# A change to a kernel

A Trainium2 kernel in raw Bass. Each change is traced through the code before it is run; then its result is given, and at the end why.

## The inputs

From the reference program:

~~~python
D_MODEL = 1024
BATCH = 1
SEQ = 1024
DEPTH = 2
POOL_WINDOWS = (2, 4, 8, 16)
POOL_GROUPS = len(POOL_WINDOWS)
POOL_WIDTH = D_MODEL // 2
POOL_GROUP_DIM = POOL_WIDTH // POOL_GROUPS
DIFF_HEADS = 4
DIFF_WIDTH = D_MODEL - POOL_WIDTH
DIFF_VDIM = DIFF_WIDTH // DIFF_HEADS
DIFF_QKDIM = DIFF_VDIM // 2
AB_IN = POOL_WIDTH + 3 * DIFF_WIDTH
Q_BLOCK = 128
ROPE_THETA = 10000.0
MLSTM_HEADS = 4
MLSTM_V_WIDTH = D_MODEL
MLSTM_VDIM = MLSTM_V_WIDTH // MLSTM_HEADS
MLSTM_QKDIM = MLSTM_VDIM // 2
MLSTM_QK_WIDTH = MLSTM_HEADS * MLSTM_QKDIM
MLSTM_IN = 2 * MLSTM_QK_WIDTH + 2 * MLSTM_V_WIDTH + 2 * MLSTM_HEADS
MLSTM_CONV = 4
MLSTM_CHUNK = 64
D_FF = 2816
FFN_CONV = 3
N_EVEN = (DEPTH + 1) // 2
N_ODD = DEPTH // 2
RMS_EPS = 1e-6
NEG_INF = -1e30
kernel_name = 'hybrid_pool_diffattn_mlstm_convffn'
~~~

The reference program's inputs, by name, type and shape:

~~~text
x: float32 [1, 1024, 1024]
positions: int32 [1, 1024]
ab_norm_g: float32 [1, 1024]
ab_w_in: float32 [1, 1024, 2048]
pool_w: float32 [1, 4, 128, 128]
pool_scale: float32 [1, 512]
q_norm_g: float32 [1, 64]
k_norm_g: float32 [1, 64]
lambda_q1: float32 [1, 64]
lambda_k1: float32 [1, 64]
lambda_q2: float32 [1, 64]
lambda_k2: float32 [1, 64]
subln_g: float32 [1, 128]
ab_w_out: float32 [1, 1024, 1024]
ml_norm_g: float32 [1, 1024]
ml_w_in: float32 [1, 1024, 3080]
ml_conv_w: float32 [1, 4, 1024]
ml_conv_b: float32 [1, 1024]
ml_gate_b: float32 [1, 8]
ml_out_norm_g: float32 [1, 1024]
ml_w_out: float32 [1, 1024, 1024]
ffn_norm_g: float32 [2, 1024]
ffn_w_up: float32 [2, 1024, 5632]
ffn_conv_w: float32 [2, 3, 5632]
ffn_conv_b: float32 [2, 5632]
ffn_w_down: float32 [2, 2816, 1024]
~~~

## The kernel

This version passes the check below. Parts that the changes do not touch are left out, as marked.

~~~python
import math
from contextlib import ExitStack
import concourse.bass as bass
from concourse import mybir
import numpy as np
F32 = mybir.dt.float32
F32R = mybir.dt.float32r
I32 = mybir.dt.int32
ALU = mybir.AluOpType
ACT = mybir.ActivationFunctionType
AX = mybir.AxisListType.X
P = 128
D = 1024
S = 1024
KC = D // P
TB = S // P
HALF = 512
HEADS = 4
QKD = 64
# ... lines 20 to 57 left out
N_CB = 1 + HEADS
def program(nc, x_in, pos_in, wall, pool_w, params, lam4, consts, invf, scratch, out):
    with ExitStack() as ctx:
# ... lines 61 to 91 left out
        cst = small("consts", N_CB * P)
        ones = small("ones", P)
        selq = small("sel_q", 2)
# ... lines 95 to 104 left out
        qz = at("q_raw", [P, S], F32, r_res)
# ... lines 106 to 109 left out
        sqq = at("q_squares", [P, S], F32, r_res + 3 * K4)
        sqk = at("k_squares", [P, S], F32, r_res + 4 * K4)
        on = at("o_normed", [P, TB, P], F32, r_res + 4 * K4)
        vz = at("v_raw", [P, S], F32, r_res + 4 * K4)
        wc = at("w_combined", [P, S], F32, r_res + 5 * K4)
        cosT = at("cos", [P, S], F32, r_res + 6 * K4)
        sinT = at("sin", [P, S], F32, r_res + 7 * K4)
        wT = at("w_T", [P, 2, HALF], F32, r_m1)
# ... lines 118 to 123 left out
        ang = at("angle", [P, S], F32, r_b + 9 * K4)
        turn = at("turns", [P, S], F32, r_b + 10 * K4)
        turni = at("turns_int", [P, S], I32, r_b + 11 * K4)
        red = at("angle_reduced", [P, S], F32, r_b + 12 * K4)
# ... lines 128 to 134 left out
        lamp = at("lam_products", [P, 2 * QKD], F32, r_b + 15 * K4)
        lams = small("lam_sums", 4)
# ... lines 137 to 147 left out
        pj = ctx.enter_context(nc.psum_tensor("pj", [P, 2, S], F32))
        dn = ctx.enter_context(nc.psum_tensor("dn", [P, 2, S], F32))
        sc = dn[:, :, :].rearrange("p a s -> p (a s)")
        xt = pj[:, 1, 0:HALF]
        po = pj[:, 1, HALF:HALF + P]
        ojunk = pj[:, 1, HALF + P:HALF + 2 * P]
        def cb(i, rows=P):
            return cst[0:rows, i * P:(i + 1) * P]
# ... lines 156 to 158 left out
        def sem(name):
            return ctx.enter_context(nc.semaphore(name))
# ... lines 161 to 167 left out
        k_sum = sem("k_sum")
# ... lines 169 to 171 left out
        xt_free = sem("xt_free")
        w_ready = sem("w_ready")
        tile_done = sem("tile_done")
# ... lines 175 to 180 stand in the diff
        s_resload = [[sem(f"s_resload{l}_{c}") for c in range(KC)] for l in range(2)]
        dve_chain = sem("dve_chain")
        xt_hi = [sem(f"xt_hi{p}") for p in range(4)]
# ... lines 184 to 187 left out
        stat_act = [sem(f"stat_act{p}") for p in range(4)]
# ... lines 189 to 202 left out
        half_job = {}
        def half(*key):
# ... lines 205 to 212 stand in the diff
                half(*key)
        for key in (("u", 0), ("u", 1), ("PW", 0), ("u", 2), ("PW", 1), ("u", 3), ("PW", 2), ("PW", 3)):
            for t in range(2):
                half(*key, t)
# ... lines 217 to 222 left out
        def pe_take(pe, j):
            if j >= 2:
                pe.wait_ge(pj_free[j % 2], j // 2)
# ... lines 226 to 242 stand in the diff
            t, part = divmod(u, 4)
            key = (kind, g, t)
            if u == 0:
                pe.wait_ge(w_ready, n + 1)
            o = half_take(pe, key) if part == 0 else bank(key)
            wsl = n % W_RING
            for k in (2 * part, 2 * part + 1):
                a, b = whi[:, wsl, k * P:(k + 1) * P], wlo[:, wsl, k * P:(k + 1) * P]
                for m, (w, x) in enumerate([(a, X[0]), (a, X[1]), (b, X[0])]):
                    ins = pe.matmul(o, w, x[:, k, t * HALF:(t + 1) * HALF],
                                    start=(k == 0 and m == 0), stop=(k == KC - 1 and m == 2))
            if u == 3:
                ins.then_inc(first_half, 1)
            elif u == 7:
                ins.then_inc(tile_done, 1)
        def pe_group(pe, n, j, X, k, first, last, hi_sem=None, lo_sem=None, landed=None):
# ... lines 259 to 267 left out
            prods = [(a, X[0]), (a, X[1]), (b, X[0])]
            for m, (w, x) in enumerate(prods):
                for t in range(2):
                    ins = pe.matmul(o[:, t * HALF:(t + 1) * HALF], w, x[:, k, t * HALF:(t + 1) * HALF],
# ... lines 272 to 274 left out
        def pe_tile(pe, n, j, X, ready=None, order=range(KC)):
            for q, k in enumerate(order):
                if ready:
                    pe_group(pe, n, j, X, k, q == 0, q == KC - 1, ready[0], ready[1], q + 1)
                else:
                    pe_group(pe, n, j, X, k, q == 0, q == KC - 1)
        def pe_stat(pe, ph, stage):
            if stage == 0:
                pe.wait_ge(norm_acc[ph], KC - 1)
                for i in range(TB):
                    ins = pe.matmul(dn[:, 0, i * P:(i + 1) * P], ssum[:, i * P:(i + 1) * P], ones[:, :], start=True, stop=True)
            else:
                pe.wait_ge(stat_act[ph], 2)
                for i in range(TB):
                    ins = pe.transpose(dn[:, 0, i * P:(i + 1) * P], sqt[:, i * P:(i + 1) * P], ident)
            ins.then_inc(stat_pe[ph], 1)
        def act_stat(act, ph):
            act.wait_ge(stat_pe[ph], 1)
            sums = dn[:, 0, :].rearrange("p (i a) -> p i a", i=TB)[:, :, 0]
            act.activation(std[:, 0:TB], sums, ACT.Sqrt, bias=epsc[:, 0:1], scale=1.0 / D).then_inc(stat_act[ph], 1)
            act.wait_ge(stat_dve[ph], 1)
            src = rstd[:, 0:TB].rearrange("p (i a) -> p i a", a=1).to_broadcast([P, TB, P])
            act.activation(sqt[:, :].rearrange("p (i a) -> p i a", i=TB), src, ACT.Copy).then_inc(stat_act[ph], 1)
            act.wait_ge(stat_pe[ph], 2)
            act.activation(rbc[:, :], dn[:, 0, :], ACT.Copy).then_inc(stat_act[ph], 1)
        def dve_stat(dve, ph):
            dve.wait_ge(stat_act[ph], 1)
            dve.reciprocal(rstd[:, 0:TB], std[:, 0:TB]).then_inc(stat_dve[ph], 1)
        def act_norm(act, ph, c, X, src, ready, value):
            act_norm_high(act, ph, c, X, src, ready, value)
            act_norm_square(act, ph, c, src)
        def act_norm_high(act, ph, c, X, src, ready, value):
            act.wait_ge(ready, value)
            act.activation(X[0][:, c, :], src, ACT.Copy, scale=pc(PC_NORM + ph * KC + c)).then_inc(xt_hi[ph], 1)
        def act_norm_square(act, ph, c, src):
            if c == 0:
                act.activation(ssum[:, :], src, ACT.Square).then_inc(norm_sq[ph], 1)
            else:
                if c > 1:
                    act.wait_ge(norm_acc[ph], c - 1)
                act.activation(sqt[:, :], src, ACT.Square).then_inc(norm_sq[ph], 1)
        def dve_norm(dve, ph, c, X, src):
            dve.wait_ge(xt_hi[ph], c + 1)
            dve.scalar_tensor_tensor(X[1][:, c, :], src, pc(PC_NORM + ph * KC + c), X[0][:, c, :].bitcast(F32),
                                     ALU.mult, ALU.subtract).then_inc(xt_lo[ph], 1)
        def pool_norm(pool, ph, c):
# ... lines 321 to 323 left out
            pool.tensor_tensor(ssum[:, :], ssum[:, :], sqt[:, :], ALU.add).then_inc(norm_acc[ph], 1)
# ... lines 325 to 337 left out
        o_std = sem("o_std")
        o_rstd = sem("o_rstd")
# ... lines 340 to 349 stand in the diff
        s_pwt = sem("s_pwt")
        set_dve = sem("set_dve")
# ... lines 352 to 354 left out
        def n_groups(i):
            return 1 if i < 4 else 2
        xt_use = {}
# ... lines 358 to 376 stand in the diff
        def xt_filled(eng, key):
            eng.wait_ge(xt_full, xt_use[key] + 1)
        def sc_at(i, c):
            return 2 * HALF * (i % 2) + HALF * c if i < 4 else 2 * HALF * c
# ... lines 381 to 388 stand in the diff
            if m == 0 and g:
                act.wait_ge(st_dve, g)
            act.activation(std[:, 16 * m:16 * m + 16], xt[:, 0:16], ACT.Copy).then_inc(xt_free, 1)
        def act_root_stat(act, g):
            act.wait_ge(xt_free, xt_use["ST", g, 1] + 1)
# ... lines 394 to 399 left out
        def act_wide(act, g):
# ... lines 401 to 405 left out
            src = rstd[:, r:r + 16].rearrange("p (i a) -> p i a", a=1).to_broadcast([P, 16, QKD])
            act.activation(rkb[:, :].rearrange("p (i a) -> p i a", i=16), src, ACT.Copy).then_inc(wide, 1)
        def pe_KB(pe, g, t):
            key = ("KB", g, t)
            pe.wait_ge(wide, g + 1)
            o = half_take(pe, key)
            for i in range(4):
                ins = pe.transpose(o[:, i * P:(i + 1) * P], rkb[:, (4 * t + i) * P:(4 * t + i + 1) * P], ident)
            ins.then_inc(kb_pe, 1)
        def dve_KB(dve, g, t):
            key = ("KB", g, t)
            dve.wait_ge(kb_pe, 2 * g + t + 1)
            dve.wait_ge(k_sum, g + 1)
            dst = kf[:, g % 2, t * HALF:(t + 1) * HALF]
            half_done(dve.tensor_tensor(dst, dst, bank(key), ALU.mult), key)
        def roped_k(eng, g):
            half_evacuated(eng, ("KB", g, 0))
# ... lines 423 to 434 stand in the diff
                                               ALU.mult, ALU.mult))
        def dve_rope_sum(dve, g, m):
            dst = (qf, kf)[m][:, g % 2, :]
            dve.tensor_tensor(dst, dst, (qr, kr)[m][:, :], ALU.add).then_inc((roped, k_sum)[m], 1)
        def sp_turn(sp, g, m):
            src, dst = ((qz, qr), (kz, kr))[m]
            if g == 0 and m:
                sp.wait_ge(k0_free, 1)
# ... lines 443 to 452 stand in the diff
                b = a ^ 1
                sp.dma_start(dst[32 * a:32 * a + 32, :], src[32 * b:32 * b + 32, :]).then_inc((q_rot, k_rot)[m], 16)
        def pe_VT(pe, g, t):
            key = ("VT", g, t)
            half_evacuated(pe, ("v", g, t))
# ... lines 458 to 461 left out
        def act_VT(act, g, t):
            key = ("VT", g, t)
# ... lines 464 to 466 left out
            half_done(act.activation(vtok[:, g % 2, t * HALF:(t + 1) * HALF], bank(key), ACT.Copy), key)
        def tile0(kind, g):
            return 3 * g + ("q", "k", "v").index(kind)
        def dve_evac0(dve, kind, g, t):
            key = (kind, g, t)
            dst = {"q": qz, "k": kz, "v": vz}[kind]
            if t == 0:
                dve.wait_ge(first_half, first_halves[kind, g])
            else:
                dve.wait_ge(tile_done, tile0(kind, g) + 1)
            if t == 0 and g:
                if kind == "q":
                    dve.wait_ge(q_rot, 64 * g)
                if kind == "k":
                    dve.wait_ge(k_rot, 64 * g)
            if kind == "v" and t == 0:
                xt_filled(dve, ("ST", g, 1))
            half_done(dve.tensor_tensor(dst[:, t * HALF:(t + 1) * HALF], bank(key), rbc[:, t * HALF:(t + 1) * HALF], ALU.mult), key)
        first_halves = {}
        for key in [("v", 0)] + [(kind, g) for g in range(1, HEADS) for kind in "qkv"] + [("u", t) for t in range(POOL_G)]:
            first_halves[key] = len(first_halves) + 1
        def dve_evac_first(dve):
            dve.wait_ge(stat_act[0], 3)
            dve.wait_ge(tile_done, 1)
            for t in range(2):
                half_done(dve.tensor_tensor(qz[:, t * HALF:(t + 1) * HALF], bank(("q", 0, t)), rbc[:, t * HALF:(t + 1) * HALF],
                                            ALU.mult), ("q", 0, t))
            dve.wait_ge(tile_done, 2)
            dve.tensor_tensor(kz[:, :], pj[:, 1, :], rbc[:, :], ALU.mult).then_inc(k0_free, 1)
        def act_sq0(act, kind, g):
            if kind == "q":
                half_evacuated(act, ("q", g, 0))
# ... lines 499 to 505 stand in the diff
                    half_evacuated(act, ("k", g, 1))
                else:
# ... lines 508 to 512 left out
                dst, src = sqk, kz
            act.activation(dst[:, :], src[:, :], ACT.Square).then_inc(qk_sq, 1)
        def pe_scores(pe, h, i):
            a = TB * h + i
# ... lines 517 to 524 stand in the diff
            width = P * (i + 1)
            for t in range(0, width, HALF):
                e = min(width, t + HALF)
# ... lines 528 to 531 left out
        def pe_T(pe, h, i, g):
# ... lines 533 to 535 left out
            xt_take(pe, ("T", h, i, g))
            for b in range(4 * g, min(4 * g + 4, i + 1)):
                ins = pe.transpose(xt[:, (b % 4) * P:(b % 4 + 1) * P], wc[:, b * P:(b + 1) * P], ident)
            ins.then_inc(xt_full, 1)
        def pe_PV(pe, h, i):
            a = TB * h + i
            if i == 0:
                half_evacuated(pe, ("VT", h, 0))
            if i == 4:
                half_evacuated(pe, ("VT", h, 1))
            pe.wait_ge(xt_free, xt_use["T", h, i, n_groups(i) - 1] + 1)
# ... lines 547 to 553 left out
        def pe_OT_half(pe, h, t):
# ... lines 555 to 558 left out
            for i in range(4):
                ins = pe.transpose(xt[:, i * P:(i + 1) * P], on[:, 4 * t + i, :], ident)
            ins.then_inc(xt_full, 1)
        def act_OT_half(act, h, t):
            key = ("OT", h, t)
            xt_filled(act, key)
            act.activation(cat0[:, POOL_G + h, t * HALF:(t + 1) * HALF], xt, ACT.Copy, scale=sub8[:, 0:1]).then_inc(xt_free, 1)
        def pe_OT_last(pe):
            h = HEADS - 1
            pe.wait_ge(o_norm, HEADS)
            half_evacuated(pe, ("PW", POOL_G - 1, 0))
            half_evacuated(pe, ("PW", POOL_G - 1, 1))
# ... lines 571 to 578 left out
        def pe_PW(pe, t):
# ... lines 580 to 583 left out
            for half in range(2):
                o = half_take(pe, ("PW", t, half))
                pe.matmul(o, pwt[:, g * P:(g + 1) * P], prr[:, half * HALF:(half + 1) * HALF], start=True, stop=True).then_inc(pw_done, 1)
        def act_PW(act, t):
            g = pool_group(t)
            for half in range(2):
                act.wait_ge(pw_done, 2 * t + half + 1)
                half_done(act.activation(cat0[:, g, half * HALF:(half + 1) * HALF], bank(("PW", t, half)), ACT.Copy,
                                         scale=pc(PC_POOL + g)), ("PW", t, half))
        def dve_pool(dve, t, part):
            n, w = 3 * HEADS + t, WINDOWS[pool_group(t)]
            if part < 2:
# ... lines 596 to 599 left out
                if t == 0 and part == 0:
                    roped_k(dve, HEADS - 1)
                    xt_filled(dve, ("ST", HEADS - 1, 1))
# ... lines 603 to 605 left out
                at0 = part * HALF
                if t and part == 0:
                    dve.wait_ge(pool_r, t)
                half_done(dve.tensor_tensor(pu[:, PAD + at0:PAD + at0 + HALF], bank(("u", t, part)), rbc[:, at0:at0 + HALF], ALU.mult),
# ... lines 610 to 612 left out
                half_evacuated(dve, ("u", t, 0))
                half_evacuated(dve, ("u", t, 1))
            src, lag, m = pu, 1, 0
            while lag < w:
                if (lag > 2) == (part == 2):
                    link(dve, dve.tensor_tensor(ps[m][:, PAD:], src[:, PAD:], src[:, PAD - lag:PAD + S - lag], ALU.add))
                src, lag, m = ps[m], 2 * lag, 1 - m
            if part == 1:
                return
            if t:
                dve.wait_ge(pw_done, 2 * t)
# ... lines 624 to 660 stand in the diff
                last = h == HEADS - 1
                def group(G):
                    t, u = divmod(G, KC)
                    if last:
                        pe_unit(pe, 3 * HEADS + t, "u", t, u, X)
                        if G in PW_AT:
                            pe_PW(pe, PW_AT.index(G))
                    else:
                        pe_unit(pe, 3 * (h + 1) + t, "qkv"[t], h + 1, u, X)
                        if G == 9:
                            pe_stat_qk(pe, h + 1, 0)
# ... lines 672 to 678 stand in the diff
                    if i == TB - 1 and not last:
                        pe_KB(pe, h + 1, 1)
                    for G in between:
# ... lines 682 to 684 left out
                    for G in middle:
                        group(G)
                    if i and n_groups(i - 1) == 2:
                        pe_T(pe, h, i - 1, 1)
                    if h and i in (OT_STEP, OT_STEP + 1):
                        pe_OT_half(pe, h - 1, i - OT_STEP)
                    for G in after:
# ... lines 692 to 698 stand in the diff
                pe_T(pe, h, TB - 1, 0)
                if not last:
# ... lines 701 to 706 left out
        def act_exp(act, h, i, c):
# ... lines 708 to 712 left out
            width, at0 = P * (i + 1), sc_at(i, c)
            act.activation(pr[:, c, 0:width], sc[:, at0:at0 + width], ACT.Exp, bias=nmax[:, r:r + 1], scale=-1.0,
                           accum_out=rsum[:, r:r + 1]).then_inc(exp_done, 1)
        def act_copyT(act, h, i, g):
            a = TB * h + i
            idx = groups_before(a) + g
            xt_filled(act, ("T", h, i, g))
# ... lines 720 to 725 left out
            act.activation(wT[:, idx % 2, 0:width], xt[:, 0:width], ACT.Copy).then_inc(xt_free, 1)
# ... lines 727 to 751 left out
        def act_mixer0(act):
# ... lines 753 to 759 left out
            act.wait_ge(s_const, 16 * N_CONST)
            act.activation(ang[:, :], posi[:, :], ACT.Copy, scale=invc[:, 0:1]).then_inc(turn_in, 1)
# ... lines 762 to 768 stand in the diff
            act.activation(cosT[:, :], redc[:, :], ACT.Sin, bias=halfpi[:, 0:1], scale=-1.0).then_inc(tabs, 1)
            act_sq0(act, "q", 0)
            act_sq0(act, "k", 0)
            act_copy_stat(act, 0, 0)
# ... lines 773 to 779 stand in the diff
            for h in range(HEADS):
                last = h == HEADS - 1
                if last:
                    roped_k(act, HEADS - 1)
                    xt_filled(act, ("ST", HEADS - 1, 1))
                    act.dma_start(pwt[:, :], pool_w).then_inc(s_pwt, 16)
                def extras(G):
# ... lines 787 to 796 left out
                        if G == 19:
                            act_wide(act, h + 1)
# ... lines 799 to 805 stand in the diff
                    if i:
                        act_copyT(act, h, i - 1, 0)
# ... lines 808 to 810 left out
                    for G in middle:
                        extras(G)
                    if i and n_groups(i - 1) == 2:
                        act_copyT(act, h, i - 1, 1)
                    if h and i in (OT_STEP, OT_STEP + 1):
                        act_OT_half(act, h - 1, i - OT_STEP)
                    for G in after:
# ... lines 818 to 824 stand in the diff
                act_copyT(act, h, TB - 1, 0)
                if not last:
# ... lines 827 to 835 left out
        def dve_mask(dve, h, i):
            a, at0 = TB * h + i, sc_at(i, 0)
            apart = sc_at(i, 1) - at0
            dve.wait_ge(scores_done, a + 1)
            both = sc[:, at0:at0 + 2 * apart].rearrange("p (c t) -> p c t", c=2)[:, :, i * P:(i + 1) * P]
            mask = cb(CB_MASK_QK).rearrange("p (a t) -> p a t", a=1).to_broadcast([P, 2, P])
            dve.tensor_tensor(both, both, mask, ALU.add).then_inc(masked, 1)
        def dve_max(dve, h, i, c):
            a, at0 = TB * h + i, sc_at(i, c)
            r, col = 2 * (a % 2) + c, 32 * (h % 2) + 2 * i + c
            dve.wait_ge(masked, a + 1)
            s = sc[:, at0:at0 + P * (i + 1)]
            dve.tensor_scalar(s, s, rstd[:, col:col + 1], None, ALU.mult, ALU.min,
                              accum_out=nmax[:, r:r + 1]).then_inc(maxed, 1)
        def dve_combine(dve, h, i):
# ... lines 851 to 856 left out
            if a:
                hb, ib = divmod(a - 1, TB)
                xt_filled(dve, ("T", hb, ib, n_groups(ib) - 1))
            dve.scalar_tensor_tensor(wc[:, 0:width], pr[:, 1, 0:width], beta[:, a % 2:a % 2 + 1], pr[:, 0, 0:width],
                                     ALU.mult, ALU.add).then_inc(combined, 1)
        def dve_turns_off(dve):
            two_pi = 2 * math.pi
            c1 = 6.28125
            c2 = round((two_pi - c1) * 2 ** 20) / 2 ** 20
# ... lines 866 to 871 stand in the diff
            for cmp, edge, by in ((ALU.is_gt, math.pi, -two_pi), (ALU.is_lt, -math.pi, two_pi)):
# ... lines 873 to 885 stand in the diff
            link(dve, dve.tensor_scalar(nlam[:, :], nlam[:, :], -LAM_INIT, None, ALU.add))
        def act_cats0(act, which):
# ... lines 888 to 896 left out
        def dve_mixer0(dve):
# ... lines 898 to 900 left out
            link(dve, dve.memset(selq[:, :], 0.0))
            link(dve, dve.memset(selq[0:QKD, 0:1], 1.0))
            dve.memset(selq[QKD:P, 1:2], 1.0).then_inc(set_dve, 1)
# ... lines 904 to 913 left out
            for c in range(KC):
                dve_norm(dve, 0, c, XA, xin[:, c, :])
                if c:
                    dve.wait_ge(norm_sq[0], c + 1)
                    if c > 1:
# ... lines 919 to 940 stand in the diff
                    if last:
                        if G % KC == 3:
# ... lines 943 to 951 left out
                    if G % 4 == 3:
                        dve_evac0(dve, "qkv"[G // KC], g, G % KC // 4)
                    if G == 9:
                        dve_turned(dve, g, 0)
                    if G == 10:
                        dve_straight(dve, g, 0)
# ... lines 958 to 961 left out
                    if G == 18:
                        dve_straight(dve, g, 1)
# ... lines 964 to 975 stand in the diff
                        extras(G)
                    if i == 0 and h:
                        dve_tail(dve, h - 1)
                    for G in middle:
                        extras(G)
# ... lines 981 to 987 stand in the diff
            dve_cats0(dve, range(EARLY0 // 2, EARLY0))
        ORDER0 = (4, 5, 6, 3, 2, 1, 0, 7)
        EARLY0 = 5
        def cat_ready0(eng, c):
            if c < POOL_G:
                half_evacuated(eng, ("PW", POOL_G - 1 - c, 0))
                half_evacuated(eng, ("PW", POOL_G - 1 - c, 1))
            elif c < KC - 1:
                eng.wait_ge(xt_free, xt_use["OT", c - POOL_G, 1] + 1)
            else:
                evacuated(eng, jobs["OT", HEADS - 1])
        def act_cat(act, l, c, X, src):
            act.activation(X[0][:, c, :], src, ACT.Copy).then_inc(cat_hi[l], 1)
        def dve_cat(dve, l, q, c, X, src):
            dve.wait_ge(cat_hi[l], q + 1)
            dve.tensor_tensor(X[1][:, c, :], src, X[0][:, c, :].bitcast(F32), ALU.subtract).then_inc(cat_lo[l], 1)
        def pe_out_group(pe, l, X, order, d, q):
            ready = (cat_hi[l], cat_lo[l], q + 1) if d == 0 else ()
            pe_group(pe, (T_OUT0, T_OUT1)[l] + d, jobs[f"out{l}", d], X, order[q], q == 0, q == KC - 1, *ready)
        def pe_out(pe, l, X, order, begun, early, before_last, given=0):
# ... lines 1008 to 1012 left out
            for d, q in first[given:] + [(d, q) for d in range(begun) for q in range(early, KC)]:
                if (d, q) == first[-2]:
                    before_last(pe)
                pe_out_group(pe, l, X, order, d, q)
            for d in range(begun, KC):
                pe_tile(pe, base + d, jobs[f"out{l}", d], X, None, order)
        def act_out_norm(act, l, X):
            for d in range(KC):
                j = jobs[f"out{l}", d]
                act_norm(act, 2 * l + 1, d, X, res[:, d, :], pj_free[j % 2], j // 2 + 1)
        def dve_out(dve, l, X):
            base = (T_OUT0, T_OUT1)[l]
            for d in range(KC):
# ... lines 1026 to 1028 left out
                dve.tensor_tensor(res[:, d, :], pj[:, j % 2, :], res[:, d, :], ALU.add).then_inc(pj_free[j % 2], 1)
                evacuated(dve, j)
                dve_norm(dve, 2 * l + 1, d, X, res[:, d, :])
# ... lines 1032 to 1038 left out
        SH = 8
        PAIRS = FP - 2
        DN_FULL = (4 * PAIRS + 4, 2 * PAIRS)
        class Ffn:
            def __init__(self, l):
                self.l = l
                self.X = (XB, XA)[l]
# ... lines 1046 to 1057 left out
            def n_down(self, p, half):
                return 6 * p + (self.T0 + 8 + half)
# ... lines 1060 to 1065 left out
        def pe_up(pe, f, p, s, e, m, stage=None, ready=False):
# ... lines 1067 to 1072 left out
            for k in range(KC):
# ... lines 1074 to 1076 left out
                prods = [(whi, f.X[0]), (whi, f.X[1]), (wlo, f.X[0])]
                for q, (w, x) in enumerate(prods):
                    for t in range(2):
                        ins = pe.matmul(o[:, t * HALF:(t + 1) * HALF], w[:, wsl, k * P:(k + 1) * P],
                                        x[:, k, t * HALF:(t + 1) * HALF], start=(k == 0 and q == 0), stop=(k == KC - 1 and q == 2))
                if stage and k in stage:
                    pe_stat(pe, 2 * f.l + 1, stage[k])
            ins.then_inc(tile_done, 1)
        def pe_down(pe, f, p, s):
            pe.wait_ge(act_lo[f.l], 2 * p + 2)
            for half in range(2):
                n, wsl = f.n_down(p, half), f.n_down(s, half) % W_RING
                pe.wait_ge(w_ready, n + 1)
                for c in range(KC // 2):
                    d = KC // 2 * half + c
# ... lines 1092 to 1094 left out
                    for e in range(2):
                        at0 = HALF * e + P * c
# ... lines 1097 to 1125 left out
        def pe_quad(pe, f, d, inner):
# ... lines 1127 to 1135 left out
            for i in inner:
                pe.wait_ge(act_lo[f.l], 2 * PAIRS + i + 1)
                at0 = HALF * (d % 2) + P * i
# ... lines 1139 to 1167 left out
        def dve_tap(dve, f, p, e, m, q):
# ... lines 1169 to 1176 left out
            dve.scalar_tensor_tensor(y[:, :], h[:, SH - lag:SH - lag + S], f.tap(j, m, q), y[:, :],
                                     ALU.mult, ALU.add).then_inc(taps[f.l], 1)
# ... lines 1179 to 1207 left out
        def dve_share(dve, f, p, d):
            half, c = divmod(d, KC // 2)
# ... lines 1210 to 1212 left out
            else:
                dve.wait_ge(tile_done, f.n_down(p, half) + 1)
# ... lines 1215 to 1217 left out
            dve.tensor_tensor(res[:, d, :], dn[:, d % 2, :], res[:, d, :], ALU.add).then_inc(dn_free[d % 2], 1)
        def dve_quad_share(dve, f, d):
# ... lines 1220 to 1226 left out
            dve.tensor_tensor(res[:, d, :], quad_out(f, d), res[:, d, :], ALU.add).then_inc(free, 1)
# ... lines 1228 to 1232 left out
        def dve_ffn(dve, l):
# ... lines 1234 to 1239 left out
            dve.wait_ge(stat_act[2 * l + 1], 3)
# ... lines 1241 to 1290 left out
        for kind in ("q", "k", "v0", "v1"):
# ... lines 1292 to 1365 left out
        st = dn[:, 0, 0:P]
        numb = [dn[:, 0, HALF:HALF + VW], dn[:, 1, 0:VW]]
        dc = dn[:, 1, HALF:HALF + VW]
        ax_free = [sem(f"ax_free{i}") for i in range(2)]
        axj = {}
        for h in range(HEADS):
            if h == 0:
                for key in (("COLS", 0), ("KT", 0)):
                    axj[key] = len(axj)
            for key in (("HT0", h), ("HT1", h)):
# ... lines 1376 to 1382 stand in the diff
        q_scaled = sem("q_scaled")
        m_scaled = sem("m_scaled")
# ... lines 1385 to 1406 left out
        def ax_take(pe, key):
# ... lines 1408 to 1410 left out
            return dn[:, j % 2, :]
        def ax_full(eng, key):
            eng.wait_ge(ax_pe, axj[key] + 1)
            return dn[:, axj[key] % 2, :]
        def ax_done(ins, key):
            ins.then_inc(ax_free[axj[key] % 2], 1)
        def ax_evacuated(eng, key):
            eng.wait_ge(ax_free[axj[key] % 2], axj[key] // 2 + 1)
# ... lines 1419 to 1433 left out
        def pe_cols(pe):
            o = ax_take(pe, ("COLS", 0))
            pe.wait_ge(stat_act[2], 3)
# ... lines 1437 to 1449 left out
        def pe_turn(pe, key, src):
            o = ax_take(pe, key)
            for i in range(TB):
                ins = pe.transpose(o[:, i * P:(i + 1) * P], src(i), ident)
# ... lines 1454 to 1518 left out
        LEAD = (4, 0, 0, 4)
        def chunk_fill(h, c):
            per = 2 if h == HEADS - 1 else 3
            at0 = LEAD[h] + per * c
# ... lines 1523 to 1529 stand in the diff
                pe_mix1_group(pe, "q", 0, k)
                if k == 3:
                    pe_stat(pe, 2, 1)
# ... lines 1533 to 1569 left out
        def pe_HT(pe, h):
            pe.wait_ge(hn_done, h + 1)
            for half in range(2):
                pe_turn(pe, (f"HT{half}", h), lambda i: nb[:, i, half * P:(half + 1) * P])
        def act_center1(act, kind, h):
            m = "qk".index(kind)
# ... lines 1576 to 1585 left out
        def act_silu1(act, kind, h):
            m = "qk".index(kind)
# ... lines 1588 to 1607 left out
        def act_KT(act, h):
            src = ax_full(act, ("KT", h))
            for c in range(TB):
                ins = act.activation(kw[:, c, :], src[:, c * P:(c + 1) * P], ACT.Copy, scale=col(1, c, h))
# ... lines 1612 to 1626 left out
        def act_sig(act, h, half):
            evacuated(act, job1(f"o{half}", h))
            act.activation(so[:, half, :], so[:, half, :], ACT.Sigmoid).then_inc(m_sig, 1)
# ... lines 1630 to 1645 left out
        def act_layer1(act):
# ... lines 1647 to 1661 left out
            src = ax_full(act, ("COLS", 0))
# ... lines 1663 to 1696 left out
        def dve_conv1(dve, kind, h):
# ... lines 1698 to 1702 left out
            for q in range(ML_CONV - 1):
# ... lines 1704 to 1706 left out
                dve.scalar_tensor_tensor(t[:, :], hb[:, SH - lag:SH - lag + S], pc(base + q), t[:, :],
                                         ALU.mult, ALU.add).then_inc(m_taps, 1)
        def dve_evac1(dve, kind, h):
            n, j = tile1(kind, h), job1(kind, h)
            dve.wait_ge(tile_done, n + 1)
            if kind in "qk":
                i = 2 * h + "qk".index(kind)
                dst = hb[:, SH:SH + S]
                if i:
                    dve.wait_ge(m_taps, 3 * i)
            else:
                dst = so[:, int(kind[1]), :]
                if h:
                    dve.wait_ge(m_cat, 2 * h)
            dve.tensor_tensor(dst, pj[:, j % 2, :], rbc[:, :], ALU.mult).then_inc(pj_free[j % 2], 1)
        def dve_gates(dve):
# ... lines 1723 to 1727 left out
            dve.tensor_scalar(g_li[:, :], g_li[:, :], pc(PC_GATEB, HEADS), None, ALU.add).then_inc(g_dve, 1)
            dve.tensor_scalar(g_f[:, :], g_f[:, :], pc(PC_GATEB + 1, HEADS), None, ALU.add).then_inc(g_dve, 1)
            link(dve, dve.memset(hb[:, 0:SH], 0.0))
            dve.memset(gmp[:, 0:1], 0.0).then_inc(m_scaled, 1)
        def dve_gates_rest(dve):
# ... lines 1733 to 1752 left out
            dve.tensor_tensor(g_t[:, :], g_b[:, :], g_cm[:, :], ALU.add).then_inc(g_dve, 1)
# ... lines 1754 to 1757 left out
        def dve_MB(dve, h):
            mask = cb(CB_MASK_ST).rearrange("p (a t) -> p a t", a=1).to_broadcast([P, TB, P])
            dve.wait_ge(s_decay_row, 16 * (h + 1))
            dve.tensor_tensor(dm[:, :, :], dm[:, :, :], mask, ALU.add).then_inc(d_in, 1)
# ... lines 1762 to 1772 left out
        def dve_state(dve, h, c):
# ... lines 1774 to 1780 left out
            else:
                dve.scalar_tensor_tensor(cst_state[:, :], cst_state[:, :], decay(h, c), dc, ALU.mult, ALU.add).then_inc(state_done, 1)
# ... lines 1783 to 1800 left out
        def dve_HT(dve, h, half):
            key = (f"HT{half}", h)
            src = ax_full(dve, key)
            dve.wait_ge(m_sig, 2 * h + half + 1)
            dve.scalar_tensor_tensor(cat1[:, 2 * h + half, :], src, pc(PC_OUTG + 2 * h + half), so[:, half, :],
                                     ALU.mult, ALU.mult).then_inc(m_cat, 1)
            dve.wait_ge(m_cat, 2 * h + half + 1)
            ax_done(dve.memset(mtmp[:, 0:1], 0.0), key)
        def dve_layer1(dve):
# ... lines 1810 to 1816 left out
            dve_stat(dve, 2)
            dve.wait_ge(stat_act[2], 3)
# ... lines 1819 to 1859 left out
        def sp_rows(sp, h):
# ... lines 1861 to 1864 left out
            else:
                sp.wait_ge(ax_pe, axj["COLS", 0] + 1)
# ... lines 1867 to 1873 stand in the diff
                    sp.wait_ge(g_act, 4)
                    sp.dma_start(scratch[KC, 0:HEADS, :], rows[0:HEADS, :]).then_inc(s_rows_out, 16)
# ... lines 1876 to 1888 left out
        def pool_layer1(pool):
            for n in range(T_MIX1, T_FFN1):
# ... lines 1891 to 1897 left out
                if n == T_MIX1 + 1:
                    pool_norm(pool, 2, KC - 1)
# ... lines 1900 to 1906 stand in the diff
            sp_load(sp, 0, 0)
            sp.dma_start(par[:, :], params).then_inc(s_par, 16)
# ... lines 1909 to 1913 left out
            sp.dma_start(idt[:, :], consts[0, :, 0:P]).then_inc(s_const, 16)
            sp.dma_start(cst[:, :], consts[0, :, P:(1 + N_CB) * P]).then_inc(s_const, 16)
            sp.dma_start(invc[:, :], invf).then_inc(s_const, 16)
            sp.dma_start(lamt[:, :], lam4).then_inc(s_const, 16)
# ... lines 1918 to 1971 left out
def weight_stream(ab_w_in, ab_w_out, ml_w_in, ml_w_out, ffn_w_up, ffn_w_down):
    a = columns(ab_w_in[0])
    order0 = [4 + 4 * m + h for h in range(HEADS) for m in range(3)] + list(reversed(range(POOL_G)))
    def ffn(l):
# ... lines 1976 to 1979 left out
        for p in range(FP):
            tiles += [up[2 * p], up[FC + 2 * p], up[2 * p + 1], up[FC + 2 * p + 1]]
            tiles += list(pairs[p - 1]) if 0 < p < FP - 1 else []
        return tiles + list(quads)
# ... lines 1984 to 1993 left out
    tiles = [a[i] for i in order0] + list(columns(ab_w_out[0])) + ffn(0)
    tiles += list(columns(gates)) + mixer1 + list(columns(ml_w_out[0])) + ffn(1)
    return np.stack(tiles)
def param_table(v):
# ... lines 1998 to 2000 left out
    for i, g in enumerate((v["ab_norm_g"][0], v["ffn_norm_g"][0], v["ml_norm_g"][0], v["ffn_norm_g"][1])):
        put(PC_NORM + i * KC, g.reshape(KC, P).T)
    put(PC_POOL, v["pool_scale"][0].reshape(POOL_G, P).T)
# ... lines 2004 to 2011 left out
    put(PC_OUTG, v["ml_out_norm_g"][0].reshape(KC, P).T)
    t[0:HEADS, PC_GATEB:PC_GATEB + 2] = v["ml_gate_b"][0].reshape(2, HEADS).T
# ... lines 2014 to 2060 left out
~~~

## The check

Each version is built for the chip and then run in the instruction-level simulator with its race detector on. The run must end, and the outputs must be finite and agree with the reference within bounds. A version can fail by a data race, a semaphore race, a deadlock, NaN or inf, wrong values, a read of memory that it has not written, or a refusal by the build. The simulator fills memory that was never written with NaN and refuses most reads of bytes that still belong to an earlier tile.

## Change 1, to the kernel above

~~~diff
--- before.py
+++ after.py
@@ -175,6 +175,7 @@
         pj_free = [sem(f"pj_free{i}") for i in range(2)]
         dn_full = [sem(f"dn_full{i}") for i in range(2)]
         dn_free = [sem(f"dn_free{i}") for i in range(2)]
+        N_CONST = 4
         s_const = sem("s_const")
         s_par = sem("s_par")
         s_xin = [sem(f"s_xin{c}") for c in range(KC)]
@@ -205,8 +206,6 @@
             half_job[key] = len(half_job)
         for t in range(2):
             half("q", 0, t)
-        for key in (("v", 0, 0), ("v", 0, 1), ("KB", 0, 0), ("KB", 0, 1), ("VT", 0, 0), ("VT", 0, 1)):
-            half(*key)
         for g in range(1, HEADS):
             for key in (("q", g, 0), ("q", g, 1), ("k", g, 0), ("k", g, 1), ("v", g, 0), ("KB", g, 0), ("KB", g, 1),
                         ("v", g, 1), ("VT", g, 0), ("VT", g, 1)):
@@ -226,17 +225,34 @@
             return pj[:, j % 2, :]
         def evacuated(eng, j):
             eng.wait_ge(pj_free[j % 2], j // 2 + 1)
+        open_free = sem("open_free")
+        open_bank = {"KB": 0, "v": 1, "VT": 1}
+        vt0_free = sem("vt0_free")
+        open_turn = {(kind, 0, t): (sem0, at0 + t) for kind, sem0, at0 in (("KB", open_free, 1), ("v", open_free, 3), ("VT", vt0_free, 1))
+                     for t in range(2)}
         def bank(key):
+            if key in open_turn:
+                return dn[:, open_bank[key[0]], key[2] * HALF:(key[2] + 1) * HALF]
             b = half_job[key] % 2
             return pj[:, 0, b * HALF:(b + 1) * HALF]
         def half_take(pe, key):
+            if key in open_turn:
+                if key[0] == "KB":
+                    pe.wait_ge(stat_act[0], 3)
+                return bank(key)
             i = half_job[key]
             if i >= 2:
                 pe.wait_ge(half_free[i % 2], i // 2)
             return bank(key)
         def half_done(ins, key):
+            if key in open_turn:
+                ins.then_inc(open_turn[key][0], 1)
+                return
             ins.then_inc(half_free[half_job[key] % 2], 1)
         def half_evacuated(eng, key):
+            if key in open_turn:
+                eng.wait_ge(*open_turn[key])
+                return
             i = half_job[key]
             eng.wait_ge(half_free[i % 2], i // 2 + 1)
         def pe_unit(pe, n, kind, g, u, X):
@@ -340,10 +356,9 @@
         o_norm = sem("o_norm")
         ot_pe = sem("ot_pe")
         tabs = sem("tabs")
-        sin_in = sem("sin_in")
+        angle_in = sem("angle_in")
         turn_in = sem("turn_in")
         red_abs = sem("red_abs")
-        lam_in = sem("lam_in")
         lam_exp = sem("lam_exp")
         pool_r = sem("pool_r")
         pw_done = sem("pw_done")
@@ -358,19 +373,35 @@
         OT_STEP = 2
         def use_xt(*key):
             xt_use[key] = len(xt_use)
+        PW_AT = (15, 23)
+        LEAD0 = 4
+        AT_BLOCK = ((2, 2, 2, 2, 3, 3, 2, 3), (2, 3, 3, 3, 3, 3, 3, 3), (2, 3, 3, 3, 3, 3, 3, 3), (3, 3, 4, 4, 4, 4, 4, 4))
+        def block_groups(h, i):
+            n, at = AT_BLOCK[h][i], sum(AT_BLOCK[h][:i]) + (LEAD0 if h == 0 else 0)
+            g = list(range(at, at + n))
+            return (g[:1], [], g[1:]) if n == 2 else (g[:1], g[1:-1], g[-1:])
+        def end_groups(h):
+            return range(sum(AT_BLOCK[h]) + (LEAD0 if h == 0 else 0), (4 if h == HEADS - 1 else 3) * KC)
+        def use_stats(h, groups):
+            for G in groups:
+                if h < HEADS - 1 and G in (9, 17):
+                    use_xt("ST", h + 1, (9, 17).index(G))
         use_xt("ST", 0, 0)
         use_xt("ST", 0, 1)
         for h in range(HEADS):
-            for i in range(1, TB + 1):
-                if i == 6 and h < HEADS - 1:
-                    use_xt("ST", h + 1, 1)
-                use_xt("T", h, i - 1, 0)
-                if i == 3 and h < HEADS - 1:
-                    use_xt("ST", h + 1, 0)
-                if n_groups(i - 1) == 2:
+            for i in range(TB):
+                between, middle, after = block_groups(h, i)
+                use_stats(h, between)
+                if i:
+                    use_xt("T", h, i - 1, 0)
+                use_stats(h, middle)
+                if i and n_groups(i - 1) == 2:
                     use_xt("T", h, i - 1, 1)
                 if h and i in (OT_STEP, OT_STEP + 1):
                     use_xt("OT", h - 1, i - OT_STEP)
+                use_stats(h, after)
+            for g in range(n_groups(TB - 1)):
+                use_xt("T", h, TB - 1, g)
         def xt_take(pe, key):
             if xt_use[key]:
                 pe.wait_ge(xt_free, xt_use[key])
@@ -381,8 +412,9 @@
         def pe_stat_qk(pe, g, m):
             pe.wait_ge(qk_sq, 2 * g + m + 1)
             xt_take(pe, ("ST", g, m))
+            squares = sqk if m else sqq if g else wc
             for i in range(TB):
-                ins = pe.matmul(xt[:, 2 * i:2 * i + 2], (sqq, sqk)[m][:, i * P:(i + 1) * P], selq[:, 0:2], start=True, stop=True)
+                ins = pe.matmul(xt[:, 2 * i:2 * i + 2], squares[:, i * P:(i + 1) * P], selq[:, 0:2], start=True, stop=True)
             ins.then_inc(xt_full, 1)
         def act_copy_stat(act, g, m):
             xt_filled(act, ("ST", g, m))
@@ -423,12 +455,12 @@
             half_evacuated(eng, ("KB", g, 1))
         def dve_turned(dve, g, m):
             dve.wait_ge((q_rot, k_rot)[m], 64 * (g + 1))
-            if g == 0:
-                dve.wait_ge(tabs, 2)
             t = (qr, kr)[m]
             link(dve, dve.scalar_tensor_tensor(t[:, :], t[:, :], (gqr, gkr)[m][:, 0:1], sinT[:, :], ALU.mult, ALU.mult))
         def dve_straight(dve, g, m):
             dst = (qf, kf)[m][:, g % 2, :]
+            if g == 0:
+                dve.wait_ge(tabs, 2)
             if g >= 2:
                 dve.wait_ge(scores_done, 8 * (g - 1))
             link(dve, dve.scalar_tensor_tensor(dst, (qz, kz)[m][:, :], gq8[:, 0:1] if m == 0 else pc(PC_KG), cosT[:, :],
@@ -443,10 +475,9 @@
             else:
                 half_evacuated(sp, ("qk"[m], g, 0))
                 half_evacuated(sp, ("qk"[m], g, 1))
-            if m:
+            if m and g:
                 xt_filled(sp, ("ST", g, 0))
-                if g:
-                    sp.wait_ge(k_sum, g)
+                sp.wait_ge(k_sum, g)
             elif g:
                 sp.wait_ge(kb_pe, 2 * g)
             for a in range(4):
@@ -499,7 +530,7 @@
                 half_evacuated(act, ("q", g, 1))
                 if g:
                     act.wait_ge(k_sum, g)
-                dst, src = sqq, qz
+                dst, src = sqq if g else wc, qz
             else:
                 if g:
                     half_evacuated(act, ("k", g, 0))
@@ -517,8 +548,8 @@
             if i == 0:
                 pe.wait_ge(roped, h + 1)
                 roped_k(pe, h)
-                if h == 0:
-                    pe.wait_ge(stat_act[0], 3)
+            if a == 1:
+                half_evacuated(pe, ("VT", 0, 1))
             exps = 2 * (a - 1) if i in (1, 2, 3) else 2 * a
             if exps:
                 pe.wait_ge(exp_done, exps)
@@ -624,37 +655,31 @@
             link(dve, dve.scalar_tensor_tensor(prr[:, :], src[:, PAD:], 1.0 / w, pu[:, PAD:], ALU.mult, ALU.subtract))
             link(dve, dve.tensor_tensor(src[:, PAD:PAD + w - 1], src[:, PAD:PAD + w - 1], icnt[:, 0:w - 1], ALU.mult))
             dve.tensor_tensor(prr[:, 0:w - 1], src[:, PAD:PAD + w - 1], pu[:, PAD:PAD + w - 1], ALU.subtract).then_inc(pool_r, 1)
-        LAG = 4
-        PW_AT = (15, 23)
-        AT_BLOCK = {False: (2, 3, 3, 3, 3, 3, 3, 3), True: (3, 3, 4, 4, 4, 4, 4, 4)}
-        def block_groups(last, i):
-            n, at = AT_BLOCK[last][i], sum(AT_BLOCK[last][:i])
-            g = list(range(at, at + n))
-            return (g[:1], [], g[1:]) if n == 2 else (g[:1], g[1:-1], g[-1:])
-        def end_groups(last):
-            return range(sum(AT_BLOCK[last]), (4 if last else 3) * KC)
+        LAG = 2
         def pe_mixer0(pe):
             X, ready = XA, (xt_hi[0], xt_lo[0])
             pe.wait_ge(set_dve, 4)
             for k in range(KC + LAG):
                 if k < KC:
                     pe_group(pe, 0, 0, X, k, k == 0, k == KC - 1, *ready, k + 1)
-                if k == KC + 1:
+                if k == KC:
                     pe.wait_ge(s_const, 16 * N_CONST)
                     pe_stat(pe, 0, 0)
                 if k >= LAG:
                     pe_group(pe, 1, 1, X, k - LAG, k == LAG, k == KC + LAG - 1)
-                if k == KC + 2:
-                    pe_stat(pe, 0, 1)
+            pe_stat(pe, 0, 1)
             for u in range(KC):
                 pe_unit(pe, 2, "v", 0, u, X)
-                if u == 2:
+                if u == 5:
                     pe.wait_ge(k0_free, 1)
                     pe_stat_qk(pe, 0, 0)
-                if u == 4:
+                if u == 7:
                     pe_stat_qk(pe, 0, 1)
-            pe_KB(pe, 0, 0)
-            pe_KB(pe, 0, 1)
+            for u in range(LEAD0):
+                pe_unit(pe, 3, "q", 1, u, X)
+                if u == 1:
+                    pe_KB(pe, 0, 0)
+                    pe_KB(pe, 0, 1)
             pe_VT(pe, 0, 0)
             pe_VT(pe, 0, 1)
             for h in range(HEADS):
@@ -672,7 +697,7 @@
                         if G == 17:
                             pe_stat_qk(pe, h + 1, 1)
                 for i in range(TB):
-                    between, middle, after = block_groups(last, i)
+                    between, middle, after = block_groups(h, i)
                     if i == TB - 1 and not last:
                         pe_KB(pe, h + 1, 0)
                     pe_scores(pe, h, i)
@@ -692,7 +717,7 @@
                         group(G)
                     if i:
                         pe_PV(pe, h, i - 1)
-                for G in end_groups(last):
+                for G in end_groups(h):
                     group(G)
                 if last:
                     pe_PW(pe, 2)
@@ -762,7 +787,7 @@
             act.wait_ge(turn_in, 1)
             act.activation(turni[:, :], ang[:, :], ACT.Copy, scale=1.0 / (2 * math.pi)).then_inc(turn_in, 1)
             act_stat(act, 0)
-            act.wait_ge(sin_in, 1)
+            act.wait_ge(angle_in, 1)
             act.activation(sinT[:, :], red[:, :], ACT.Sin).then_inc(tabs, 1)
             act.activation(redc[:, :], red[:, :], ACT.Abs).then_inc(red_abs, 1)
             act.wait_ge(red_abs, 1)
@@ -773,7 +798,7 @@
             act_copy_stat(act, 0, 1)
             act_root_stat(act, 0)
             act_wide(act, 0)
-            act.wait_ge(lam_in, 1)
+            act.wait_ge(angle_in, 2)
             act.activation(lams[:, 2:4], lams[:, 0:2], ACT.Exp).then_inc(lam_exp, 1)
             act_VT(act, 0, 0)
             act_VT(act, 0, 1)
@@ -799,7 +824,7 @@
                     elif G in PW_AT:
                         act_PW(act, PW_AT.index(G))
                 for i in range(TB):
-                    between, middle, after = block_groups(last, i)
+                    between, middle, after = block_groups(h, i)
                     act_exp(act, h, i, 0)
                     for G in between:
                         extras(G)
@@ -818,7 +843,7 @@
                         extras(G)
                     if i:
                         act_PV(act, h, i - 1)
-                for G in end_groups(last):
+                for G in end_groups(h):
                     extras(G)
                 if last:
                     act_PW(act, 2)
@@ -866,6 +891,8 @@
             c3 = two_pi - c1 - c2
             dve.wait_ge(turn_in, 2)
             for c in (c1, c2, c3):
+                if c == c3:
+                    dve_stat(dve, 0)
                 link(dve, dve.scalar_tensor_tensor(ang[:, :], turni[:, :], -c, ang[:, :], ALU.mult, ALU.add))
         def dve_fold(dve):
             two_pi = 2 * math.pi
@@ -873,13 +900,13 @@
                 link(dve, dve.tensor_scalar(turn[:, :], ang[:, :], edge, by, cmp, ALU.mult))
                 link(dve, dve.tensor_tensor(ang[:, :], ang[:, :], turn[:, :], ALU.add))
             lim = float(np.nextafter(np.float32(math.pi), np.float32(0)))
-            dve.tensor_scalar(red[:, :], ang[:, :], lim, -lim, ALU.min, ALU.max).then_inc(sin_in, 1)
+            dve.tensor_scalar(red[:, :], ang[:, :], lim, -lim, ALU.min, ALU.max).then_inc(angle_in, 1)
         def dve_lambda_sums(dve):
             q = QKD
             for m in range(2):
                 link(dve, dve.tensor_tensor(lamp[:, m * q:(m + 1) * q], lamt[:, 2 * m * q:(2 * m + 1) * q],
                                             lamt[:, (2 * m + 1) * q:(2 * m + 2) * q], ALU.mult))
-            dve.tensor_reduce(lams[:, 0:2], lamp[:, :].rearrange("p (m q) -> p m q", m=2), AX, ALU.add).then_inc(lam_in, 1)
+            dve.tensor_reduce(lams[:, 0:2], lamp[:, :].rearrange("p (m q) -> p m q", m=2), AX, ALU.add).then_inc(angle_in, 1)
         def dve_lambda(dve):
             dve.wait_ge(lam_exp, 1)
             link(dve, dve.tensor_tensor(nlam[:, :], lams[:, 3:4], lams[:, 2:3], ALU.subtract))
@@ -919,22 +946,21 @@
                         dve.wait_ge(norm_acc[0], c - 1)
                     dve.tensor_tensor(ssum[:, :], ssum[:, :], sqt[:, :], ALU.add).then_inc(norm_acc[0], 1)
             dve_turns_off(dve)
-            dve_stat(dve, 0)
             dve_fold(dve)
+            dve_evac_first(dve)
             dve_lambda_sums(dve)
-            dve_evac_first(dve)
+            dve_straight(dve, 0, 0)
             dve_turned(dve, 0, 0)
-            dve_straight(dve, 0, 0)
             dve_rope_sum(dve, 0, 0)
             dve_straight(dve, 0, 1)
             dve_turned(dve, 0, 1)
             dve_stat_qk(dve, 0)
             dve_rope_sum(dve, 0, 1)
+            dve_KB(dve, 0, 0)
+            dve_KB(dve, 0, 1)
             dve_evac0(dve, "v", 0, 0)
             dve_evac0(dve, "v", 0, 1)
-            dve_KB(dve, 0, 0)
-            dve_KB(dve, 0, 1)
-            dve_lambda(dve)
+            dve_evac0(dve, "q", 1, 0)
             for h in range(HEADS):
                 last = h == HEADS - 1
                 def extras(G):
@@ -964,12 +990,14 @@
                         dve_stat_qk(dve, g)
                         dve_rope_sum(dve, g, 1)
                 for i in range(TB):
-                    between, middle, after = block_groups(last, i)
+                    between, middle, after = block_groups(h, i)
                     if i == TB - 1 and not last:
                         dve_KB(dve, h + 1, 0)
                     dve_mask(dve, h, i)
                     dve_max(dve, h, i, 0)
                     dve_max(dve, h, i, 1)
+                    if h == 0 and i == 0:
+                        dve_lambda(dve)
                     if i == TB - 1 and not last:
                         dve_KB(dve, h + 1, 1)
                     for G in between:
@@ -981,7 +1009,7 @@
                     dve_combine(dve, h, i)
                     for G in after:
                         extras(G)
-                for G in end_groups(last):
+                for G in end_groups(h):
                     extras(G)
             dve_cats0(dve, range(EARLY0 // 2))
             dve_tail(dve, HEADS - 1)
@@ -1376,7 +1404,6 @@
                 axj[key] = len(axj)
             if h < HEADS - 1:
                 axj["KT", h + 1] = len(axj)
-        s_cst1 = sem("s_cst1")
         s_rows_out = sem("s_rows_out")
         s_decay_row = sem("s_decay_row")
         s_scale_row = sem("s_scale_row")
@@ -1523,7 +1550,7 @@
             return range(at0, at0 + per if h < HEADS - 1 else min(at0 + per, 2 * KC))
         HT_AT, KT_AT = (32, 29, 29), (40, 38, 38)
         def pe_layer1(pe):
-            pe.wait_ge(s_cst1, 16)
+            pe.wait_ge(s_const, 16 * (N_CONST + 1))
             pe_tile(pe, T_MIX1, first1, XB, (xt_hi[2], xt_lo[2]))
             pe_stat(pe, 2, 0)
             for k in range(KC):
@@ -1867,7 +1894,7 @@
             sp.dma_start(dm[:, :, :].rearrange("p c t -> p (c t)"), scratch[KC, h:h + 1, :].to_broadcast([P, S])).then_inc(s_decay_row, 16)
             sp.dma_start(qs[:, :], scratch[KC, 32 + h:33 + h, :].to_broadcast([P, S])).then_inc(s_scale_row, 16)
         def sp_layer1(sp):
-            sp.dma_start(cst[:, :], consts[1, :, P:(1 + N_CB) * P]).then_inc(s_cst1, 16)
+            sp.dma_start(cst[:, :], consts[1, :, P:(1 + N_CB) * P]).then_inc(s_const, 16)
             for n in range(T_MIX1, T_OUT1 + 4):
                 if n == tile1("o0", 0) + 4:
                     sp.wait_ge(g_ready, 1)
@@ -1900,7 +1927,6 @@
                 if n > T_OUT1 + 2:
                     pool_norm(pool, 3, n - T_OUT1 - 2)
             pool_ffn(pool, T_FFN1, 3)
-        N_CONST = 4
         block = ctx.enter_context(nc.Block())
         @block.sync
         def _(sp):
~~~

### Trace

1. The hunks, in order.
   - 175: `N_CONST = 4` moves up.
   - 205: the six g=0 half jobs (v, KB, VT) leave `half_job`.
   - 226: `open_free`, `vt0_free` and `open_turn` are added. Those six keys now live in `dn`: KB in `dn[:,0]`, v and VT in `dn[:,1]`.
   - 340: `sin_in` and `lam_in` become `angle_in`.
   - 358: `block_groups` goes by head, `LEAD0 = 4`, and `xt_use` is derived from the groups.
   - 381, 499: squares of q for g=0 go to `wc`.
   - 423: the `tabs` wait moves to `dve_straight`.
   - 443: `sp_turn` drops the ST wait for g=0.
   - 517: `pe_scores` waits for VT at a==1.
   - 624: LAG is 2, and the PE prologue is reordered.
   - 672, 692, 799, 818, 964, 981: call sites of the group helpers.
   - 762, 773, 873: `angle_in`.
   - 866: `dve_stat` runs inside the turns loop.
   - 919: DVE prologue order.
   - 1376, 1523, 1867: `s_cst1` is folded into `s_const`.
   - 1900: the old `N_CONST` goes.

2. Half-job numbering. q(0,0)=0 and q(0,1)=1; q(1,0) was 8 and is 2, so every later parity is kept. `half_take` for q(1,0) waits `half_free[0]` ≥ 1 and q(1,1) waits `half_free[1]` ≥ 1, both given by `dve_evac_first`. For g=1 the list is q0=2, q1=3, k0=4, k1=5, v0=6, KB0=7, KB1=8, v1=9, VT0=10, VT1=11. The order of taking must match within each parity, which step 3 tests.

3. Groups. Head 0 counts (2,2,2,2,3,3,2,3) from 4 give i0: 4,5; i1: 6,7; i2: 8,9; i3: 10,11; i4: 12-14; i5: 15-17; i6: 18,19; i7: 20-22; end: 23. Each of 4..23 occurs once, after the lead's 0..3. `pe_KB` for head 1 falls at i=7, after G=16..19 (v0) and before G=20 (v1), as the list needs. Heads 1 and 2 sum to 23, end 23, and i7 starts at 20. Head 3 sums to 30, end 30,31. PW at 15 and 23 is still met.

4. Order on `xt`. PE prints: between, (hidden T0), middle, T1, OT, after; the new `use_xt` loop uses the same order. Head 0: G=9 is the "after" of i=2, so ST(1,0) follows T(1,0). G=17 is the "after" of i=5, so ST(1,1) follows T(4,0) and T(4,1). For head 1, G=9 is the middle of i=3 and G=17 the between of i=6, which gives the same order as the old literals. ACT's copies sit in left-out lines of its `extras`; the old order for h ≥ 1 fits copies at G 9 and 17. Nothing printed disagrees.

5. `dn` in the opening. `dn` is four banks per partition. pe_stat uses `dn[:,0]`; v takes `dn[:,1]` with no wait. Is anything there earlier? The printed earlier writers of `dn` touch only plane 0. KB waits `stat_act[0]` ≥ 3, the completion of `rbc`'s copy out of `dn[:,0]`. VT t overwrites v t's bank after `half_evacuated(("v",0,t))`, i.e. `open_free` ≥ 3+t. DVE's increments run KB0, KB1, v0, v1 = 1,2,3,4, matching `open_turn`. VT's come from ACT on their own semaphore, so no count is shared by two engines.

6. Scores against these. a=0: `sc_at` gives 0 and 512, both in `dn[:,0]`; `roped_k` waits for KB0 and KB1. a=1: 1024 and 1536, in `dn[:,1]`; the new wait `vt0_free` ≥ 2 covers both VT copies. ACT reading VT in plane 1 while PE writes a=0 in plane 0 uses different banks, which the Trainium skill's PSUM page calls clean.

7. The squares in `wc`. `dst, src = sqq if g else wc, qz` parses as the pair ((sqq or wc), qz). PE reads `wc` after `qk_sq` ≥ 1. The next writer is `dve_combine(0,0)`, which has no `a` wait. Could it run early? DVE has passed `dve_KB(0)`, which waits `kb_pe`, set by PE after its ST matmuls. Closed. `sqk` shares bytes with `vz`; `dve_evac0` for v t=0 keeps `xt_filled(("ST",0,1))`.
   The dropped wait in `sp_turn` guarded `q_squares`, which g=0 no longer uses; the q_squares/kr overlap itself is in left-out lines. For m=0, g ≥ 1 the `elif` still waits `kb_pe`; for m=1, g ≥ 1 both waits remain.

8. Does `dve_straight(0,0)` read `qz` before its write landed? The VectorE page warns that a same-engine read-after-write needs a wait. Old code had `q_rot` first. Now `dve_lambda_sums` stands between: two linked instructions issued after the qz and kz writes. The Trainium skill describes VectorE as strict FIFO, and `link` by its use waits on `dve_chain` for the instruction just issued (its body is left out). Old `dve_straight(0,1)` took kz by the same kind of link. `straight` also waits `tabs` 2 before cos, and since it precedes `turned` for both m at g=0, sin is covered too.

9. DVE order and deadlock.
   - `dve_stat` runs before the c3 step and waits `stat_act` 1. ACT gives `turn_in` 2 first, then enters `act_stat`, which needs PE's stat 0 at k=8, dependent on DVE's already issued norm sums. No cycle.
   - PE stat 1 waits `stat_act` 2, given after `dve_stat`. `dve_evac_first` then waits 3; ACT gives that before waiting `angle_in` 1.
   - PE's ST at u=5 waits `k0_free`, which needs only tiles 0 and 1 and rbc.
   - KB waits `wide` 1, from `act_wide`, after `dve_stat_qk(0)`; before it DVE waits only for SP turns and ACT tables.
   - DVE then does KB0, KB1, v0, v1, q(1,0); PE supplies v before KB, and u=3 gives `first_half` 2, which `first_halves["q",1]` = 2 expects.
   - VT waits v's evacuation. No cycle.

10. Early `dve_evac0("q",1,0)` overwrites qz. It waits `q_rot` ≥ 64 for SP's reads; ACT's square of qz finished before `dve_stat_qk(0)` could pass. DVE extras at G=3 do not occur for head 0, so the evacuation is neither doubled nor lost. `vz` for head 1 is overwritten only after `first_half` from G=19, issued after VT(0), and PE matmuls complete in program order.

11. `angle_in`: both increments come from DVE, `red` first and the lambda sum second; ACT waits 1 then 2 in that order. `dve_lambda` after the maxima of (0,0) still precedes the first `dve_combine`, and ACT's exp comes before VT.

12. `s_const`: four loads make 64, the layer-1 load 80 = 16·5. Could the fifth's early increments satisfy a wait for 64? The DMA page warns about sharing. SP issues it after `sp_turn` waits that depend on ACT and PE having passed 64, so the four had landed. Three semaphores go and three come.

13. LAG 2: k=8 runs stat 0 and group(1,6), k=9 group(1,7); each chunk's readiness was waited by tile 0 two trips earlier. The open sums are in `pj`, the stats in `dn`.

14. Weighing. No fault was met. The riskiest new access is the scores at a=1 into the banks holding VT, closed by `half_evacuated(pe, ("VT", 0, 1))`; next is the early `qz` read, closed by the linked instructions ahead of it. What remains open is the left-out ACT extras and region offsets. The forecast is a pass.

Verdict before the run: it passes the check (chance of passing: 82 in 100).

### Result

The version passed the check. It also gave the right result on a Trainium2 chip.

## Why change 1 passed

A near version deadlocked:

~~~text
DeadlockException: Deadlock detected!
simulate(): machine quiescent with 21 timeline(s) still parked — deadlock:
  Core 0: ACT waits for PE, PE waits for ACT.
  The program has branches, so an instruction said to be still to come may never run.
  Core 0: ACT is stuck at I-9
~~~

From that version to this one:

~~~diff
--- before.py
+++ after.py
@@ -376,5 +376,5 @@
         PW_AT = (15, 23)
         LEAD0 = 4
-        AT_BLOCK = ((2, 3, 3, 3, 3, 2, 2, 2), (2, 3, 3, 3, 3, 3, 3, 3), (2, 3, 3, 3, 3, 3, 3, 3), (3, 3, 4, 4, 4, 4, 4, 4))
+        AT_BLOCK = ((2, 2, 2, 2, 3, 3, 2, 3), (2, 3, 3, 3, 3, 3, 3, 3), (2, 3, 3, 3, 3, 3, 3, 3), (3, 3, 4, 4, 4, 4, 4, 4))
         def block_groups(h, i):
             n, at = AT_BLOCK[h][i], sum(AT_BLOCK[h][:i]) + (LEAD0 if h == 0 else 0)
~~~

One place where the change can break is head 0's placement of head 1's half-bank jobs. For g=1 the order in `half_job` is v0=6, KB0=7, KB1=8, v1=9. The code's rule is that PE must take those of one parity in that order, because `half_take` waits `half_free[i % 2]` for `i // 2`.

`pe_KB(pe, h + 1, 0)` is issued only at `i == TB - 1`, and the v1 half is taken at G=20. Head 0's row `(2, 2, 2, 2, 3, 3, 2, 3)` from LEAD0=4 puts 18 and 19 in i=6 and 20 to 22 in i=7. KB0 and KB1 are therefore issued before G=20.

The near row `(2, 3, 3, 3, 3, 2, 2, 2)` puts 20 and 21 in i=6. There v1 (job 9) waits `half_free[1]` ≥ 4, whose fourth increment is DVE's evacuation of KB0 (job 7), in `dve_KB`, which waits for PE's `kb_pe`. PE itself would issue KB0 only in i=7, after that wait, so PE parks on its own later work.

The message says "ACT waits for PE, PE waits for ACT" without naming semaphores. Likely PE's side is `half_free[1]`, which ACT also increments for VT1 (job 11), and ACT's side is work that PE never reaches.

The trace in hindsight. The forecast was right. Step 3 decided it: it placed `pe_KB` for head 1 "after G=16..19 (v0) and before G=20 (v1), as the list needs", using step 2's job order; that is the property the near version lost. Step 14 ranked the scores at a=1 as the riskiest access instead, whose wait is the same in both versions. Step 4's ACT `extras`, step 7's region overlap and step 8's body of `link` rested on left-out lines. The simulator pass and the right result on the chip show no failure there in those runs, without proving each ordering.

To carry over. When work is redistributed over loop steps around a ring of numbered buffers, list each engine's take order under the new split and check it against the ring's job numbers, including jobs pinned to a fixed step.
